# A change to a kernel

A Trainium2 kernel in raw Bass. Each change is traced through the code before it is run; then its result is given, and at the end why.

## The inputs

From the reference program:

~~~python
D_MODEL = 1024
BATCH = 1
SEQ = 512
DEPTH = 1
RWKV_HEADS = 8
RWKV_HEAD = 64
RWKV_WIDTH = RWKV_HEADS * RWKV_HEAD
DECAY_LORA = 64
AAA_LORA = 64
GATE_LORA = 128
RWKV_COLS = 3 * RWKV_WIDTH + DECAY_LORA + AAA_LORA + GATE_LORA
RWKV_SPLITS = [RWKV_WIDTH, 2 * RWKV_WIDTH, 3 * RWKV_WIDTH,
               3 * RWKV_WIDTH + DECAY_LORA, 3 * RWKV_WIDTH + DECAY_LORA + AAA_LORA]
DECAY_SCALE = 0.606531
LN_X_EPS = 64e-5
ATT_HEADS = 8
ATT_HEAD = 64
ATT_WIDTH = ATT_HEADS * ATT_HEAD
ATT_COLS = 3 * ATT_WIDTH
MOBA_BLOCK = 256
MOBA_TOPK = 3
Q_BLOCK = 128
ROPE_THETA = 10000.0
GATE_COLS = 2 * D_MODEL
IN_COLS = RWKV_COLS + ATT_COLS + GATE_COLS
N_GROUPS = 4
EXPERTS_PER_GROUP = 8
N_EXPERTS = N_GROUPS * EXPERTS_PER_GROUP
EXPERT_TOPK = 2
D_EXPERT = D_MODEL // 2
NORM_EPS = 1e-6
NEG_INF = -1e30
kernel_name = 'hybrid_rwkv7_moba_hmoe'
~~~

The reference program's inputs, by name, type and shape:

~~~text
x: float32 [1, 512, 1024]
c: float32 [1, 1024]
w_ada: float32 [1, 1024, 6144]
b_ada: float32 [1, 6144]
ln1_g: float32 [1, 1024]
ln2_g: float32 [1, 1024]
w_in: float32 [1, 1024, 5376]
mu_shift: float32 [1, 1792]
w0: float32 [1, 512]
w_lora_up: float32 [1, 64, 512]
a0: float32 [1, 512]
a_lora_up: float32 [1, 64, 512]
g_lora_up: float32 [1, 128, 512]
k_k: float32 [1, 512]
k_a: float32 [1, 512]
r_k: float32 [1, 8, 64]
lnx_g: float32 [1, 512]
lnx_b: float32 [1, 512]
q_norm_g: float32 [1, 64]
k_norm_g: float32 [1, 64]
w_br_rwkv: float32 [1, 512, 1024]
w_br_moba: float32 [1, 512, 1024]
w_out: float32 [1, 1024, 1024]
w_rg: float32 [1, 1024, 4]
b_rg: float32 [1, 4]
w_re: float32 [1, 1024, 32]
b_re: float32 [1, 32]
w1: float32 [1, 32, 1024, 512]
w3: float32 [1, 32, 1024, 512]
w2: float32 [1, 32, 512, 1024]
~~~

## The kernel

This version passes the check below. Parts that the changes do not touch are left out, as marked.

~~~python
import numpy as np
import concourse.bass as bass
from concourse import mybir
from contextlib import ExitStack
P = 128
SEQ, D = 512, 1024
TT = SEQ // P
KT = D // P
HD = 64
HEADS = 8
W = HEADS * HD
CT = W // P
# ... lines 13 to 24 left out
def shape_constants():
# ... lines 26 to 34 left out
    for n, m in enumerate([1, 2, 4, 8, 16, 32]):
# ... lines 36 to 42 left out
    half = HD // 2
# ... lines 44 to 46 left out
    tiles = lambda a: a.reshape(TT, P, HD).transpose(1, 0, 2).reshape(P, TT * HD)
# ... lines 48 to 56 left out
    parts["centre"] = eye - same / HD
    at, cols = {}, 0
    for k, v in parts.items():
        at[k] = (cols, v.shape[1])
# ... lines 61 to 63 left out
VECS = [("mu_shift", 14)] + [(n, CT) for n in ("w0", "a0", "k_k", "k_a", "r_k", "lnx_g", "lnx_b")] + [("b_ada", 2 * KT), ("ln1_g", KT), ("c", KT)]
VEC_AT = {n: (sum(k for _, k in VECS[:i]), k) for i, (n, k) in enumerate(VECS)}
VEC_COLS = sum(k for _, k in VECS)
def hybrid_layer(nc, A, out):
# ... lines 68 to 71 left out
    with ctx:
# ... lines 73 to 84 left out
        mid_r = sbr("mid_r", [P, 2 * CT * SEQ + TT * 3 * W], f32r)
        tokm_r = sbr("tokm_r", [P, TT, CT, 4, P], f32r)
# ... lines 87 to 92 left out
        bank = [banks[i // 2][:, i % 2, :] for i in range(8)]
# ... lines 94 to 102 left out
        ahat = sb("ahat", [P, CT, SEQ])
        bhat = sb("bhat", [P, CT, SEQ])
        qkv = sb("qkv", [P, TT, 3 * W])
        tokm = sb("tokm", [P, TT, CT, 4, P])
# ... lines 107 to 114 left out
        shift1, scale1 = mod1[:, 0:KT], mod1[:, KT:2 * KT]
        one = small[:, 59:60]
        squares = qkv[:, :, 0:D]
        rstd_rows = bhat[:, 0, :]
        turn_bank = (1, 0, 2, 3, 4, 5, 6, 7)
        ADA_ORDER = [0, 2, 1, 3]
        ada_turn = ADA_ORDER.index
        def ada_rows_of(n):
            t, i = ((2, 2), (2, 3), (3, 2), (3, 1))[ada_turn(n)]
            return tokm[:, t, i, :, :].rearrange("p a b -> p (a b)")
        row_heads = small[:, 56:57]
        warm = hT[:, 0, 0:P]
        xp = [ring[:, 2, i, :] for i in range(8)]
        xs = [mod[:, i, :] for i in range(8)]
        lora_wa = tokm[:, 3, 3, :, :].rearrange("p a b -> p (a b)")
        decay_end = sb("decay_end", [P, CT, NCH])
        decay_end2 = sb("decay_end2", [P, TT, HEADS])
        flat = ring[:, :, :, :].rearrange("p s k n -> p (s k n)")
        def group_part(k, at, n, heads=4):
            return flat[:, 3072 * k + at:3072 * k + at + n].rearrange("p (h n) -> p h n", h=heads)
        NG = 4
        FORMS = [flat[:, 3072 * k:3072 * k + 1024].rearrange("p (f h n) -> p f h n", f=4, h=4) for k in range(NG)]
        INV, INVT = ([group_part(k, at, 256) for k in range(NG)] for at in (1024, 1280))
        PP, XX, WU, HH = ([group_part(k, at, n) for k in range(NG)] for at, n in ((1536, 256), (1792, 256), (2048, 512), (2560, 256)))
        GG, QQ = PP, INV
        HH_OF = [flat[:, 6144 * i:6144 * i + 6144].rearrange("p (g n) -> p g n", g=2)[:, :, 2560:2816] for i in range(2)]
        STATE = xs[0].rearrange("p (h n) -> p h n", h=HEADS)
        DECAYS = mod[:, 1:5, :].rearrange("p a n -> p (a n)").rearrange("p (s h n) -> p s h n", s=TT, h=HEADS)
        gqk = zr[:, 12, 0:2 * HD].rearrange("p (a d) -> p a d", a=2)
        ssq = zr[:, 12, 128:192]
# ... lines 145 to 151 stand in the diff
        rsum = zr[:, 13, 0:2 * P].rearrange("p (b n) -> p b n", b=2)
        NUNIT = HEADS // 2 * TT
        tile_of = lambda u: TT - 1 - u % TT
        ln2_bc = zr[:, 8:10, :].rearrange("p a n -> p (a n)")
        merged = zr
        msc = [zr[:, 12 + i, :] for i in range(2)]
        ada_buf = sb("ada_buf", [P, NADA, 512])
        y_squares = ada_buf[:, 1:5, :]
        gn_rows, gn_inverse, lora_g = ada_buf[:, 0, :], ada_buf[:, 1, :], ada_buf[:, 5, :]
        gates = [ada_buf[:, i, :] for i in (2, 3, 4, 2)]
        first.close()
        NSLOT = 3
        w_ring = keep("w_ring", [P, 5, KT * DE])
        picked = keep("picked", [P, 2, D])
        xT = keep("xT", [P, KT, 2 * SLOTS])
        w_ab = keep("w_ab", [P, KT * DE])
        w_qkv = keep("w_qkv", [P, KT * DE])
        silu_a, hid = (keep(n, [SLOTS, DE]) for n in ("silu_a", "hid"))
        hidT = keep("hidT", [P, 4, SLOTS])
        slot_rows = keep("slot_rows", [SLOTS, NPASS], i32)
        row_weight = keep("row_weight", [SLOTS, NPASS])
        now = keep("now", [P, 2], i32)
        passes = keep("passes", [1, 1 + MAXOV], i32)
        pair_slots = keep("pair_slots", [P, NEXP // 2], i32)
        keep("w_pad", [P, 600 + NPASS - NEXP // 2])
        w_tok = keep("w_tok", [P, 2, KT * DE])
        W1_IN = [w_ab[:, :], w_tok[:, 1, :], w_ring[:, 4, :]]
        W3_IN = [w_tok[:, 0, :], w_ring[:, 1, :], w_qkv[:, :]]
        W2_IN = [w_ring[:, 2, :], w_ring[:, 3, :], w_ring[:, 0, :]]
        w13_view = lambda flat: flat.rearrange("p (k n) -> p k n", k=KT)
        w2_view = lambda flat: flat.rearrange("p (k n) -> p k n", k=4)
# ... lines 183 to 191 left out
        h2T_high = [ap.rearrange("p (k n) -> p k n", k=4) for ap in (
            xT_flat[:, 0:512], xT_flat[:, 512:1024], rt[:, 1024:1536], qkv.rearrange("p t n -> p (t n)")[:, 4096:4608])]
# ... lines 194 to 234 left out
        br_a, br_v, br_mm = sem("br_a"), sem("br_v"), sem("br_mm")
# ... lines 236 to 241 left out
        pt_mm, pt_a, pv_mm, pv_out = sem("pt_mm"), sem("pt_a"), sem("pv_mm"), sem("pv_out")
# ... lines 243 to 277 left out
        gn_mm, gn_v, gn_a = sem("gn_mm"), sem("gn_v"), sem("gn_a")
        w_ada = A["w_ada"].rearrange("b p (k n) -> b p k n", k=KT)
        R0, R1, R2, T0, ZR, QF, MF = 0, 1, 2, 3, 5, 6, 7
        flat_of = {R0: ring[:, 0, :, :].rearrange("p k n -> p (k n)"), R1: ring[:, 1, :, :].rearrange("p k n -> p (k n)"),
                   R2: ring[:, 2, :, :].rearrange("p k n -> p (k n)"), T0: tokm[:, 0:2, :, :, :].rearrange("p t c a b -> p (t c a b)"),
                   ZR: zr[:, 0:KT, :].rearrange("p k n -> p (k n)"), QF: qkv[:, :, :].rearrange("p t n -> p (t n)"), MF: mod[:, :, :].rearrange("p a n -> p (a n)")}
        part_of = {R0: ring_r[:, 0, :, :].rearrange("p k n -> p (k n)"), R1: ring_r[:, 1, :, :].rearrange("p k n -> p (k n)"),
                   T0: tokm_r[:, 0:2, :, :].rearrange("p t c q n -> p (t c q n)"),
                   QF: mid_r[:, 2 * CT * SEQ:], MF: mod_r[:, :, :].rearrange("p a n -> p (a n)")}
# ... lines 287 to 291 left out
        NTH_OF = {(kind, n): sum(w == v for _, _, w in FIRST[:i]) + 1 for i, (kind, n, v) in enumerate(FIRST)}
        Z_N = [256] + [384] * 4
        MIX_AT = {("z", n): KT * sum(Z_N[:n]) for n in range(5)}
        MIX_AT.update({("att", n): KT * (sum(Z_N) + 256 * n) for n in range(6)})
        mix_n = lambda kind, n: Z_N[n] if kind == "z" else 256
        def land(eng, kind, n):
            eng.wait_ge(ring_in[BUF_OF[kind, n]], 16 * NTH_OF[kind, n])
        def first_view(kind, n):
            if kind == "ada":
                return flat_of[BUF_OF[kind, n]].rearrange("p (k n) -> p k n", k=KT)
            return flat_of[BUF_OF[kind, n]][:, 0:KT * mix_n(kind, n)].rearrange("p (k n) -> p k n", k=KT)
        def parts_view(kind, n):
            size, buf = KT * mix_n(kind, n), BUF_OF[kind, n]
            lo = part_of[buf][:, 0:size]
            hi = part_of[buf][:, 4096 - 2048:4096] if kind == "att" else part_of[MF][:, 0:size] if buf == R0 else part_of[T0][:, 0:size] if buf == R1 else part_of[QF][:, 3072:3072 + size]
            return tuple(f.rearrange("p (k n) -> p k n", k=KT) for f in (hi, lo))
        items = []
        blocks_of = lambda name, k: A[name].rearrange("b p (k n) -> b p k n", k=k)
        w_gate = blocks_of("w_gate", KT)
        N_BEFORE_MERGE = len(items)
        for b, name in enumerate(("w_br_rwkv", "w_br_moba")):
            items += [(blocks_of(name, CT)[0], mg_mm, KT * (b + 1))]
            items += [(w_gate[2 * b + j], mg_mm, KT * b + 4 * (j + 1)) for j in range(2)]
        items += [(blocks_of("w_out", KT)[j], out_mm, TT * (j + 1)) for j in range(2)]
        slot_of = [2, 4, 3, 0, 4, 1, 4, 0]
        nth_in_slot = [slot_of[:i].count(v) + 1 + sum(w == v for _, _, w in FIRST) for i, v in enumerate(slot_of)]
        last_in_slot = [max([j for j in range(i) if slot_of[j] == v], default=None) for i, v in enumerate(slot_of)]
        def slot_view(i, k=KT):
            return slot_flat(slot_of[i]).rearrange("p (k n) -> p k n", k=k)
        def slot_flat(v, ring=ring, tokm=tokm):
            return (ring[:, v, :, :].rearrange("p k n -> p (k n)") if v < NRING else
                    tokm[:, (0, 2)[v - NRING]:(2, 4)[v - NRING], :, :, :].rearrange("p t c a b -> p (t c a b)"))
# ... lines 324 to 333 stand in the diff
        Z_CUTS = 2 * 5 + KT + 2 * 6
        z_cut_count = lambda n: 2 * n + (0, 4, KT)[min(n, 2)]
        z_half_count = lambda n, half: ((0, 6), (5, 7))[n][half] if n < 2 else z_cut_count(n) + half
        h_cut_count = lambda k: k + (4 if k >= 4 else 1)
        att_cut_count = lambda n: z_cut_count(5) + 2 * n
        cut_count = lambda n: Z_CUTS + 2 * n + (KT if n == 5 else 0)
        def cut_views(i):
            return tuple(slot_flat(v, ring_r, tokm_r).rearrange("p (k n) -> p k n", k=KT) for v in (CUT[CUT_OF[i]][1], slot_of[i]))
        h_hi, h_lo = x_r[:, :, :], hT_r[:, :, :]
        m_hi, m_lo = hT_r[:, :, :], zr_r[:, 0:KT, :]
        qkv_r = mid_r[:, 2 * CT * SEQ:].rearrange("p (t n) -> p t n", t=TT)
        br_hi = qkv_r[:, :, 0:D]
        y_hi = (zr_r[:, 8:8 + CT, :], qkv_r[:, :, D:D + SEQ])
        y_lo = tuple(mid_r[:, CT * SEQ * b:CT * SEQ * (b + 1)].rearrange("p (k n) -> p k n", k=CT) for b in range(2))
        y_of = (ahat, bhat)
# ... lines 349 to 355 stand in the diff
        ADA_Q = (22, 38, 54, 64)
        block = ctx.enter_context(nc.Block())
        @block.sync
        def _(sp):
            for t in range(TT):
                sp.dma_start(x[:, t, :], A["x"][P * t:P * t + P, :]).then_inc(s_sum[t], 16)
            for kind, n, buf in FIRST:
                if (kind, n) in FREE_FOR:
                    sp.wait_ge(*FREE_FOR[kind, n])
                if kind == "ada":
                    src = w_ada[n]
                else:
                    src = A["w_mix"][:, MIX_AT[kind, n]:MIX_AT[kind, n] + KT * mix_n(kind, n)].rearrange("p (k n) -> p k n", k=KT)
                if (kind, n) == ("ada", 2):
                    sp.dma_start(first_view(kind, n)[:, 0:4, :], src[:, 0:4, :]).then_inc(ring_in[buf], 16)
                    sp.dma_start(first_view(kind, n)[:, 4:KT, :], src[:, 4:KT, :]).then_inc(s_ada2, 16)
                    continue
                sp.dma_start(first_view(kind, n), src).then_inc(ring_in[buf], 16)
                if (kind, n) == ("ada", 3):
                    sp.dma_start(lora_wa[0:64, :], A["w_lora_up"]).then_inc(s_lora_w, 16)
                    sp.dma_start(lora_wa[64:128, :], A["a_lora_up"]).then_inc(s_lora_w, 16)
            sp.wait_ge(att_mm, 12)
            sp.dma_start(lora_g, A["g_lora_up"]).then_inc(s_lora_w, 16)
            def ada_pieces(first, last):
                for q in range(first, last):
                    if q >= NADA:
                        sp.wait_ge(ada_used, q - NADA + 1)
                    n, k = 4 + q // KT, q % KT
                    sp.dma_start(ada_buf[:, q % NADA, :], w_ada[n, :, k, :]).then_inc(ada_ld[q % NADA], 16)
            for i, (src, _, _) in enumerate(items):
                before = last_in_slot[i]
# ... lines 387 to 390 left out
                if i == N_BEFORE_MERGE + 2:
                    sp.wait_ge(gn_done, CT)
# ... lines 393 to 396 left out
                    sp.wait_ge(pv_out, NUNIT)
# ... lines 398 to 405 left out
                dst = slot_view(i)[:, 0:k, 0:n] if n <= 512 else slot_view(i, k)
                sp.dma_start(dst, src).then_inc(ring_in[slot_of[i]], 16)
                if i in (2, 4, 5, 6):
                    at = (2, 4, 5, 6).index(i)
# ... lines 410 to 412 left out
            def load_half(dst, src, half, landed):
                part = slice(2048 * half, 2048 * half + 2048)
                sp.dma_start(dst[:, part], src[:, part]).then_inc(landed, 16)
            def load_w13_parts(e):
                c = e % NSLOT
                for q in range(4):
                    part = slice(1024 * q, 1024 * q + 1024)
# ... lines 420 to 441 left out
            for half, done in enumerate((TT + 3, 2 * TT + 1)):
# ... lines 443 to 457 left out
            for e in (LAST - 1, LAST):
                sp.wait_ge(w2_mm, e - NSLOT + 1)
                landed = w2_part[e - LAST + 1]
                for q in range(len(landed)):
                    part = slice(4096 // len(landed) * q, 4096 // len(landed) * (q + 1))
# ... lines 463 to 482 left out
        mm_at = lambda half, e: len(MM_EVENTS) * half + MM_EVENTS.index(e) + 1
        v_at = lambda half, e: len(V_EVENTS) * half + V_EVENTS.index(e) + 1
        a_at = lambda half, e: len(A_EVENTS) * half + A_EVENTS.index(e) + 1
# ... lines 486 to 493 left out
        def _(act):
# ... lines 495 to 510 left out
            def cut_first(kind, n, half):
                if half == 0:
                    land(act, kind, n)
                ks = slice(4 * half, 4 * half + 4)
# ... lines 515 to 542 left out
            def att_copy(g):
                h, t = g // 2, 2 * (g % 2)
                act.wait_ge(att_mm, g + 1)
                act.activation(qkv[:, t:t + 2, 256 * h:256 * h + 256], bank[4 + g % 3][:, :].rearrange("p (t n) -> p t n", t=2), ACT.Copy).then_inc(att_out, 1)
# ... lines 547 to 639 left out
            for half in range(2):
                for ev in A_EVENTS:
# ... lines 642 to 644 left out
                    for k in range(NG):
# ... lines 646 to 649 left out
                        elif ev == "wu":
                            src, dst = b_[:, :], WU[k]
                        elif ev == "h":
                            src, dst = b_[:, 0:256], HH[k]
                        elif ev == "m5":
# ... lines 655 to 661 left out
                for n in range(4):
                    at = 4 * half + n
                    act.wait_ge(out_y, at + 1)
                    act.activation(y_squares[:, :, CH * at:CH * at + CH], bank[2 * n + 1][:, 0:256].rearrange("p (c t) -> p c t", c=CT), ACT.Square)
                    act.activation(ahat[:, :, CH * at:CH * at + CH], bank[2 * n + 1][:, 0:256].rearrange("p (c t) -> p c t", c=CT), ACT.Copy).then_inc(out_a, 1)
            def turned_qk(i):
                j = QK_ORDER[i]
                act.wait_ge(qk_mm, i + 1)
                act.activation((qT, kT)[j // 4][:, j % 4, :], bank[QK_BANK[i]][:, :], ACT.Copy, scale=(1.0 if j // 4 else -HD ** -0.5)).then_inc(qk_a, 1)
            def gate_out(ct):
                act.wait_ge(gn_mm, GN_MM[f"gate{ct}"])
                if ct == 3:
                    act.wait_ge(gn_done, 1)
                act.activation(gates[ct], bank[GATE_BANK[ct]][:, :], ACT.Copy).then_inc(gn_a, 1)
            for i in range(3):
                turned_qk(i)
            act.wait_ge(gn_mm, GN_MM["squares"])
            act.activation(gn_rows, bank[3][:, :], ACT.Sqrt, bias=eps_x, scale=1.0 / HD).then_inc(gn_a, 1)
            turned_qk(3)
            act.activation(small[:, 57:58], one, ACT.Exp)
            def exps(u):
                i, at = tile_of(u), 8 * (u % 4)
                if u >= 3:
                    act.wait_ge(pt_mm, u - 2)
                act.wait_ge(max_v, u + 1)
                for odd in range(2):
                    act.activation(PROB[u % 3][:, odd, 0:P * (i + 1)], banks[u % 2][:, odd, 0:P * (i + 1)], ACT.Exp, bias=stat[:, at + odd:at + odd + 1],
                                   scale=-1.0, accum_out=stat[:, at + 4 + odd:at + 5 + odd]).then_inc(exp_a, 1)
            def turned_probs(u):
                n = P * (tile_of(u) + 1)
                act.wait_ge(pt_mm, u + 1)
# ... lines 693 to 706 stand in the diff
            def cut_branch_weights(b, q):
                if q == 0:
                    ring_wait(act, br_item(b))
                cut_branch(br_hi[:, :, quarter(q)], slot_view(br_item(b), CT)[:, :, quarter(q)])
            exps(0)
            gate_out(0)
            gate_out(1)
            exps(1)
            for u in range(NUNIT):
                turned_probs(u)
                if u + 2 < NUNIT:
                    exps(u + 2)
                if u in GATE_AT:
                    gate_out(GATE_AT[u])
# ... lines 721 to 728 stand in the diff
            for j in range(2 * KT):
                act.wait_ge(mg_mm, j + 1)
                if j >= 2:
                    act.wait_ge(mg_v, j - 1)
                act.activation(msc[j % 2], bank[2 + j % 2][:, :], ACT.Sigmoid).then_inc(mg_sig, 1)
                if j >= 4 and j % 2 == 0:
                    ada_copy(2 + j // 2)
                if j == 2:
                    act.wait_ge(pv_out, NUNIT)
                    for k in range(CT):
                        cut_branch(y_hi[1][:, k, :], bhat[:, k, :])
                if j == 5:
                    for q in range(2):
                        cut_branch_weights(1, q)
                if j == KT:
                    for q in range(2, 4):
                        cut_branch_weights(1, q)
                if j in CUT_AFTER:
                    cut_item(CUT_AFTER[j])
            ada_copy(10)
            ada_copy(11)
            for k in range(KT):
                act.wait_ge(mg_v, KT + k + 1)
                if k == 0:
                    act.wait_ge(mg_mm, 2 * KT)
                cut_hi(m_hi[:, k, :], merged[:, k, :])
            cut_item(5)
            def half_square(n, t):
                act.wait_ge(x2_done, TT * n + t + 1)
                if n or t:
# ... lines 759 to 824 left out
        def _(pool):
# ... lines 826 to 831 left out
            pool.wait_ge(prep_done, CT)
            pool.wait_ge(lora_mm, 2 * CT)
# ... lines 834 to 836 left out
            heads = lambda ap: ap.rearrange("p (h d) -> p h d", d=HD)
            for i in range(2 * TT):
                t, q = i // 2, heads(qkv[:, i // 2, W * (i % 2):W * (i % 2) + W])
                seq(pool.tensor_tensor(heads(turn_buf), q, q, ALU.mult))
                n = HD // 2
# ... lines 842 to 846 left out
            pool.tensor_scalar(ssq, ssq, 1.0 / HD, NORM_EPS, ALU.mult, ALU.add).then_inc(ssq_qk, 1)
            pool.wait_ge(rstd_qk, 1)
            pool.wait_ge(s_gqk, 32)
            for i in range(2 * TT):
                t, q = i // 2, heads(qkv[:, i // 2, W * (i % 2):W * (i % 2) + W])
                bc = lambda ap: ap.unsqueeze(1).to_broadcast([P, HEADS, ap.shape[1]])
                cos2, sin2 = (bc(const(n)[:, HD * t:HD * t + HD]) for n in ("cos2", "sin2"))
                seq(pool.tensor_tensor(q, q, ssq[:, 8 * i:8 * i + 8].unsqueeze(2).to_broadcast([P, HEADS, HD]), ALU.mult))
                seq(pool.tensor_tensor(q, q, bc(gqk[:, i % 2, :]), ALU.mult))
                half = HD // 2
                t1 = heads(turn_buf)
                pool.tensor_tensor(t1[:, :, 0:half], q[:, :, half:HD], sin2[:, :, 0:half], ALU.mult)
                seq(pool.tensor_tensor(t1[:, :, half:HD], q[:, :, 0:half], sin2[:, :, half:HD], ALU.mult))
# ... lines 860 to 862 left out
            for ct in range(CT):
# ... lines 864 to 867 left out
            for ct in range(CT):
                y_ = ahat[:, ct, :]
                pool.wait_ge(gn_v, 2 + ct + 1)
                pool.wait_ge(gn_a, 1 + ct + 1)
# ... lines 872 to 903 left out
        def _(dve):
# ... lines 905 to 929 left out
            halves = lambda ap: ap.rearrange("p (a b i) -> p a b i", a=2, b=2)
            def mod1_half(b):
                dve.wait_ge(ada_mm, ADA_COLS_AT[2 + b])
                seq(dve.tensor_tensor(halves(mod1)[:, :, b, :], halves(bank[0][:, 0:16])[:, :, b, :], halves(bias1)[:, :, b, :], ALU.add))
                c = slice(4 * b, 4 * b + 4)
# ... lines 935 to 946 left out
            def cut_first(kind, n, half):
                hi_, lo_ = parts_view(kind, n)
                ks = slice(4 * half, 4 * half + 4)
# ... lines 950 to 998 left out
            def hats(ct):
# ... lines 1000 to 1002 left out
                seq(dve.tensor_tensor(bhat[:, ct, :], xp[7], xp[3], ALU.mult))
# ... lines 1004 to 1007 left out
            def ended_forms(ct):
# ... lines 1009 to 1011 left out
                dve.tensor_tensor(chunks(xp[1]), chunks(bhat[:, ct, :]), end, ALU.mult)
# ... lines 1013 to 1060 left out
            def masked_forms(half, k):
                dve.wait_ge(solve_mm[k], mm_at(half, "ab"))
                for odd in range(2):
                    dst = FORMS[k][:, :, odd::2, :].rearrange("p (i f) h n -> p i (f h) n", i=2)
                    dve.tensor_tensor(dst, bank[2 * k + odd][:, :].rearrange("p (i f n) -> p i f n", i=2, f=4), causal, ALU.mult).then_inc(solve_v[k], 1)
                dve.wait_ge(solve_v[k], v_at(half, "mo"))
                dve.tensor_tensor(FORMS[k][:, 0], FORMS[k][:, 0], bc4("eye2"), ALU.add).then_inc(solve_v[k], 1)
            def chunk_decays():
                for half in range(2):
                    for c in range(2):
                        ins = dve.tensor_copy(decay_end2[HD * c:HD * c + HD, :, half::2],
                                              decay_end[HD * half:HD * half + HD, :, c::2].rearrange("p t s -> p s t"))
# ... lines 1073 to 1076 left out
            def next_state(half, n):
                at, to = 4 * half + n, slice(HD * (1 - n % 2), HD * (1 - n % 2) + HD)
# ... lines 1079 to 1088 left out
            def queries_added(half, k):
                a_, sc, g = bank[2 * k], 2 * half + k // 2, k % 2
                dve.wait_ge(solve_mm[k], mm_at(half, "q"))
                for c in range(2):
                    rows, toks = slice(HD * c, HD * c + HD), slice(P * sc + CH * c, P * sc + CH * c + CH)
                    for odd in range(2):
                        ins = dve.tensor_tensor(QQ[k][rows, odd::2, :], f4(a_[rows, 256:512])[:, odd::2, :],
                                                zr[HD * odd:HD * odd + HD, 2 * g:2 * g + 2, toks], ALU.add)
                ins.then_inc(solve_v[k], 1)
            for half in range(2):
                for ev in V_EVENTS[3:-1]:
                    for k in range(NG):
# ... lines 1101 to 1106 left out
                        elif ev == "m0":
                            dve.wait_ge(solve_v[k], v_at(half, "tt"))
                            ins = dve.tensor_tensor(INVT[k], FORMS[k][:, 0], bc4("level0_t"), ALU.mult)
                        elif ev[0] == "p":
                            ins = dve.tensor_tensor(PP[k], f4(b_[:, 0:256]), bc4("level" + ev[1]), ALU.mult)
                        elif ev == "g":
# ... lines 1113 to 1127 left out
                    masked_forms(1, 0)
                    next_state(0, 3)
                    for k in range(1, NG):
                        masked_forms(1, k)
                else:
                    queries_added(1, 0)
                    queries_added(1, 1)
                    next_state(1, 0)
                    queries_added(1, 2)
                    next_state(1, 1)
                    queries_added(1, 3)
                    next_state(1, 2)
            def norm_inverse(half):
                c = slice(256 * half, 256 * half + 256)
                dve.wait_ge(gn_a, 1)
                dve.reciprocal(gn_inverse[:, c], gn_rows[:, c]).then_inc(gn_v, 1)
            def normed(ct):
                dve.wait_ge(gn_mm, GN_MM[f"spread{ct}"])
                dve.scalar_tensor_tensor(ahat[:, ct, :], ahat[:, ct, :], col["lnx_g"][:, ct:ct + 1], bank[7][:, :], ALU.mult, ALU.mult).then_inc(gn_v, 1)
            def row_max(u):
                at = 8 * (u % 4)
                dve.wait_ge(s_mm, u + 1)
                dve.tensor_reduce(stat[:, at:at + 2], banks[u % 2][:, :, 0:P * (tile_of(u) + 1)], AX.X, ALU.min).then_inc(max_v, 1)
            def normalised(u):
                at, n = 8 * (u % 4), P * (tile_of(u) + 1)
                dve.wait_ge(exp_a, 2 * u + 2)
                seq(dve.reciprocal(stat[:, at + 6:at + 8], stat[:, at + 4:at + 6]))
                for odd in range(2):
                    prob = PROB[u % 3][:, odd, 0:n]
                    dve.tensor_scalar(prob, prob, stat[:, at + 6 + odd:at + 7 + odd], None, ALU.mult).then_inc(rsum_v, 1)
# ... lines 1158 to 1174 stand in the diff
            normalised(0)
            norm_inverse(1)
            for u in range(NUNIT):
                if u + 2 < NUNIT:
# ... lines 1179 to 1192 stand in the diff
                if q:
                    dve.wait_ge(ada_used, q)
                else:
                    dve.wait_ge(s_bias2, 16)
                dve.scalar_tensor_tensor(mod[:, n, :], ada_buf[:, q % NADA, :], small[:, 8 + k:9 + k], mod[:, n, :], ALU.mult, ALU.add).then_inc(ada_used, 1)
            for j in range(2 * KT):
                ct = j % KT
                for q in range(4 * j, 4 * j + 4):
                    ada_piece(q)
                dve.wait_ge(mg_sig, j + 1)
                if j < KT:
                    dve.tensor_tensor(merged[:, ct, :], msc[j % 2], bank[j % 2][:, :], ALU.mult).then_inc(mg_v, 1)
                else:
                    seq(dve.tensor_tensor(msc[j % 2], msc[j % 2], bank[j % 2][:, :], ALU.mult))
                    dve.tensor_tensor(merged[:, ct, :], merged[:, ct, :], msc[j % 2], ALU.add).then_inc(mg_v, 1)
                if j == 2:
                    for k in range(CT):
                        cut_branch(y_lo[1][:, k, :], bhat[:, k, :], y_hi[1][:, k, :], 4 + k + 1)
                if j == 5:
                    for q in range(2):
                        cut_branch_weights(1, q)
                if j == KT:
                    for q in range(2, 4):
                        cut_branch_weights(1, q)
                if j in CUT_AFTER:
                    cut_item(CUT_AFTER[j])
            for k in range(KT):
                cut_lo(m_lo[:, k, :], merged[:, k, :], m_hi[:, k, :], cut_count(4) + 2 + k + 1)
            cut_item(5)
            shift2, a2 = (mod[:, i:i + 2, :].rearrange("p a n -> p (a n)") for i in (2, 4))
# ... lines 1223 to 1226 left out
            out_sc = qkv.rearrange("p t n -> p (t n)")[:, 4096:6144].rearrange("p (i n) -> p i n", i=4)
            def residual(j):
# ... lines 1229 to 1232 left out
                elif j == 0:
# ... lines 1234 to 1237 left out
            def norm2(t):
# ... lines 1239 to 1242 left out
                for n in range(2):
                    c = slice(512 * n, 512 * n + 512)
                    dve.scalar_tensor_tensor(h2[:, t, c], h2[:, t, c], ln_stat[:, 12 + t:13 + t], shift2[:, c], ALU.mult, ALU.add).then_inc(h2_v, 1)
            def gained(n, t):
                c = slice(512 * n, 512 * n + 512)
# ... lines 1248 to 1383 left out
            def rows_cut(p):
                for n in range(2):
                    c = slice(512 * n, 512 * n + 512)
# ... lines 1387 to 1435 left out
        def _(pe):
# ... lines 1437 to 1481 left out
            def three_passes(dst, a, b, k, col_a, col_b, nk=KT):
                for n, (i, l) in enumerate(((0, 0), (0, 1), (1, 0))):
                    mm = pe.matmul(dst, a[i][:, k, col_a], b[l][:, k, col_b], start=(k == 0 and n == 0), stop=(k == nk - 1 and n == 2))
                return mm
            def z_part(j, ks):
                item = 0 if j < 2 else 1 + (j - 2) // 3
                at = P * (j if j < 2 else (j - 2) % 3)
                for k in ks:
                    if j == 0:
                        pe.wait_ge(cut_v, h_cut_count(k) + 1)
                    mm = three_passes(z_bank(j)[:, :], parts_view("z", item), (h_hi, h_lo), k, slice(at, at + P), slice(0, SEQ))
                return mm
            def lora(ct):
                for i, rows in enumerate((slice(0, 64), slice(64, 128))):
# ... lines 1496 to 1520 left out
            def att_unit(u):
# ... lines 1522 to 1531 left out
                for k in range(KT):
                    mm = three_passes(bank[4 + g % 3][:, at:at + 256], (h_hi, h_lo), w, k, slice(P * t, P * t + P), slice(0, 256))
# ... lines 1534 to 1589 left out
            pe.wait_ge(prep_done, CT)
            pe.wait_ge(turn_a, TT * CT)
# ... lines 1592 to 1594 left out
            def forms(half, k):
# ... lines 1596 to 1599 left out
                for j in range(2):
                    ct = 2 * (k % 2) + j
                    for f in range(4):
                        for odd, c in ((0, 0), (1, 1), (0, 1), (1, 0)):
                            rows, toks = slice(HD * odd, HD * odd + HD), slice(P * sc + CH * c, P * sc + CH * c + CH)
                            key = (bhat[rows, ct, toks], zr[rows, 4 + ct, toks])[f % 2]
                            query = (ahat[rows, ct, toks], zr[rows, ct, toks])[f // 2]
                            mm = pe.matmul(bank[2 * k + odd][CH * c:CH * c + CH, P * f + CH * j:P * f + CH * j + CH], key, query, start=True, stop=True)
                mm.then_inc(solve_mm[k], 1)
            def solve_step(half, k, ev):
                a_, b_ = bank[2 * k], bank[2 * k + 1]
                sc = 2 * half + k // 2
                for i in range(4):
                    ct, odd = head_of(k, i)
                    hc, at = slice(HD * odd, HD * odd + HD), slice(CH * i, CH * i + CH)
                    for c in range(2):
                        rows = slice(CH * c, CH * c + CH)
# ... lines 1617 to 1619 left out
                        w_, u_ = WU[k][rows, i, 0:HD], WU[k][rows, i, HD:P]
                        if ev == "t0":
                            mm = pe.matmul(a_[rows, at], tt_, const("eye2")[rows, :], start=True, stop=True)
                        elif ev == "x":
                            mm = pe.matmul(b_[rows, at], ak, V_, start=True, stop=True)
                        elif ev[0] == "p":
                            mm = pe.matmul(b_[rows, at], tt_, inv, start=True, stop=True)
                        elif ev[0] == "n":
                            mm = pe.matmul(a_[rows, at], invt, pp, start=True, stop=True)
                        elif ev == "m5":
                            mm = pe.matmul(a_[rows, 256 + CH * i:256 + CH * i + CH], pp, invt, start=True, stop=True)
                        elif ev == "wu":
                            pe.matmul(b_[rows, P * i:P * i + HD], invt, Ah, start=True, stop=True)
                        elif ev == "gh":
# ... lines 1634 to 1636 left out
                    for c in range(2):
                        rows, other = slice(CH * c, CH * c + CH), slice(CH * (1 - c), CH * (1 - c) + CH)
# ... lines 1639 to 1641 left out
                        elif ev == "wu":
                            mm = pe.matmul(b_[rows, P * i + HD:P * i + P], INVT[k][rows, i, :], XX[k][rows, i, :], start=True, stop=True)
                        elif ev == "gh":
                            mm = pe.matmul(b_[other, at], Bt, WU[k][rows, i, HD:P], start=True, stop=False)
                    if ev == "gh":
                        for c in range(2):
                            rows, other = slice(CH * c, CH * c + CH), slice(CH * (1 - c), CH * (1 - c) + CH)
                            mm = pe.matmul(b_[other, at], tokm[rows, sc, ct, 2, hc], tokm[rows, sc, ct, 0, hc], start=False, stop=True)
                mm.then_inc(solve_mm[k], 1)
            def chain(half, n):
                at, c = 4 * half + n, n % 2
                rows, to = slice(HD * c, HD * c + HD), slice(HD * (1 - c), HD * (1 - c) + HD)
                pe.wait_ge(solve_v[n], v_at(half, "q"))
                pe.wait_ge(chain_v, at)
                for k in (2 * (n // 2), 2 * (n // 2) + 1):
                    pe.wait_ge(solve_v[k], v_at(half, "g"))
                    for i in range(4):
                        h = 4 * (k % 2) + i
                        mm = pe.matmul(bank[2 * n][to, HD * h:HD * h + HD], GG[k][rows, i, :], STATE[rows, h, :], start=True, stop=True)
                mm.then_inc(chain_mm, 1)
            def outputs(half, n):
                at, rows = 4 * half + n, slice(CH * (n % 2), CH * (n % 2) + CH)
# ... lines 1664 to 1666 left out
                for k in (2 * (n // 2), 2 * (n // 2) + 1):
                    if at:
                        pe.wait_ge(solve_v[k], v_at(half, "q"))
                    for j in range(2):
                        ct = 2 * (k % 2) + j
                        dst = [bank[2 * n + 1][HD * odd:HD * odd + HD, CH * ct:CH * ct + CH] for odd in range(2)]
                        for odd in range(2):
                            i = 2 * j + odd
                            pe.matmul(dst[odd], WU[k][rows, i, HD:P], FORMS[k][rows, 2, i, :], start=True, stop=False)
                        for odd in range(2):
                            i = 2 * j + odd
                            mm = pe.matmul(dst[odd], tokm[rows, sc, ct, 0, HD * odd:HD * odd + HD], FORMS[k][rows, 3, i, :], start=False, stop=(at == 0))
                        if at:
                            for odd in range(2):
                                i = 2 * j + odd
                                mm = pe.matmul(dst[odd], STATE[rows, 2 * ct + odd, :], QQ[k][rows, i, :], start=False, stop=True)
# ... lines 1683 to 1690 left out
            for half in range(2):
                for ev in MM_EVENTS[1:]:
                    for k in range(NG):
# ... lines 1694 to 1697 left out
                        elif ev == "p1":
                            pe.wait_ge(solve_v[k], v_at(half, "n0"))
                            pe.wait_ge(solve_a[k], a_at(half, "x"))
                        elif ev[0] == "p":
                            pe.wait_ge(solve_a[k], a_at(half, f"nm{int(ev[1]) - 1}"))
                        elif ev == "nm1":
                            pe.wait_ge(solve_v[k], v_at(half, "m0"))
                            pe.wait_ge(solve_v[k], v_at(half, "p1"))
                        elif ev[0] in "nm":
                            pe.wait_ge(solve_v[k], v_at(half, "p" + ev[-1]))
                        elif ev == "wu":
                            pe.wait_ge(solve_a[k], a_at(half, "m5"))
                        elif ev == "gh":
# ... lines 1711 to 1731 left out
            def turn_qk(i):
                j = QK_ORDER[i]
                c0 = W * (j // 4) + P * (j % 4)
                for t in range(TT):
                    if i < 2:
                        pe.wait_ge(rope_done, 2 * t + 1 + j // 4)
                    mm = pe.transpose(bank[QK_BANK[i]][:, P * t:P * t + P], qkv[:, t, c0:c0 + P], ident)
                mm.then_inc(qk_mm, 1)
            def output_gate(ct):
                pe.matmul(bank[GATE_BANK[ct]][:, :], lora_g[:, P * ct:P * ct + P], zr[:, 13, :], start=True, stop=True).then_inc(gn_mm, 1)
            def spread_inverse(ct):
                rows = slice(HD * (ct // 2), HD * (ct // 2) + HD)
                for h in range(2):
                    c = 32 * ct + 16 * h
                    mm = pe.matmul(bank[7][HD * h:HD * h + HD, :], ident[rows, c:c + 1].to_broadcast([HD, HD]), gn_inverse[rows, :], start=True, stop=True)
                mm.then_inc(gn_mm, 1)
            turn_qk(0)
            turn_qk(1)
            pe.wait_ge(out_a, NCH - 1)
            turn_qk(2)
            pe.wait_ge(out_a, NCH)
            for ct in range(CT):
                mm = pe.matmul(bank[3][32 * ct:32 * ct + 32, :], const("head_ones")[:, 48:80], y_squares[:, ct, :], start=True, stop=True)
            mm.then_inc(gn_mm, 1)
            turn_qk(3)
            def scores(u):
                p, i = u // TT, tile_of(u)
                pe.wait_ge(qk_a, 2 * (p + 1))
                if u >= 2:
                    pe.wait_ge(exp_a, 2 * (u - 1))
                n, own = P * i, slice(P * i, P * i + P)
                rows = [slice(HD * odd, HD * odd + HD) for odd in range(2)]
                for odd in range(2):
                    pe.matmul(banks[u % 2][:, odd, own], ident_bf, mask_bf, start=True, stop=False)
                for odd in range(2):
                    mm = pe.matmul(banks[u % 2][:, odd, own], qT[rows[odd], p, own], kT[rows[odd], p, own], start=False, stop=True)
                if i:
                    for odd in range(2):
                        mm = pe.matmul(banks[u % 2][:, odd, 0:n], qT[rows[odd], p, own], kT[rows[odd], p, 0:n], start=True, stop=True)
                mm.then_inc(s_mm, 1)
            def turn_probs(u):
                pe.wait_ge(rsum_v, 2 * u + 2)
                if u:
                    pe.wait_ge(pt_a, u)
                for odd in range(2):
                    for kt in range(tile_of(u) + 1):
                        mm = pe.transpose(banks[2][:, odd, P * kt:P * kt + P], PROB[u % 3][:, odd, P * kt:P * kt + P], ident)
                mm.then_inc(pt_mm, 1)
# ... lines 1780 to 1791 stand in the diff
            scores(1)
            pe.wait_ge(s_lora_w, 48)
            output_gate(0)
            pe.wait_ge(qk_a, 3)
            output_gate(1)
            pe.wait_ge(gn_a, 3)
            for u in range(NUNIT):
                if u + 2 < NUNIT:
                    scores(u + 2)
                turn_probs(u)
                if u:
                    weighted(u - 1)
                if u == 0:
                    pe.wait_ge(qk_a, 4)
                    output_gate(2)
                elif u == 1:
                    pe.wait_ge(gn_a, 4)
                    pe.wait_ge(gn_v, 2)
                    spread_inverse(0)
                elif u == 2:
                    pe.wait_ge(gn_v, 3)
                    spread_inverse(1)
                elif u == 3:
                    pe.wait_ge(gn_v, 4)
                    turn_qk(4)
                elif u == 4:
                    pe.wait_ge(qk_a, 5)
# ... lines 1819 to 1841 stand in the diff
                    pe.wait_ge(gn_done, CT)
                for k in range(CT):
                    mm = three_passes(bank[j % 2][:, :], (br_hi, br_lo(b)), (y_hi[b], y_lo[b]), k, slice(P * ct, P * ct + P), slice(0, SEQ), nk=CT)
                if j == KT - 1:
                    mm.then_inc(br_mm, 1)
            def gate(j):
                b, ct = j // KT, j % KT
                i = N_BEFORE_MERGE + 3 * b + 1 + ct // 4
                pe.wait_ge(cut_v, cut_count(CUT_OF[i]) + 2)
                for k in range(KT):
                    mm = three_passes(bank[2 + j % 2][:, :], cut_views(i), (h_hi, h_lo), k,
                                      slice(P * (ct % 4), P * (ct % 4) + P), slice(0, SEQ))
                mm.then_inc(mg_mm, 1)
            def ada_rows(n):
                pe.wait_ge(ada_used, KT * (n - 3))
                if n >= 8:
                    pe.wait_ge(ada_out, n - 7)
                pe.matmul(bank[4 + n % 4][:, :], one.to_broadcast([P, P]), mod[:, n - 4, :], start=True, stop=True).then_inc(ada_mm, 1)
            for b in range(2):
                project(KT * b)
                project(KT * b + 1)
                for ct in range(KT):
                    if ct >= 2:
                        project(KT * b + ct)
                    gate(KT * b + ct)
                    if ct % 2 and KT * b + ct > 1:
                        ada_rows(3 + (KT * b + ct) // 2)
            ada_rows(11)
            pe.wait_ge(pv_out, NUNIT)
            def turn_h2(t):
                for n in range(2):
# ... lines 1873 to 1889 left out
            def out_part(n, t, ks):
                for k in ks:
                    if n == 0 and t == 0:
                        pe.wait_ge(cut_v, cut_count(4) + 2 + k + 1)
                    mm = three_passes(bank[4 + t][:, :], (m_hi, m_lo), cut_views(len(items) - 2 + n), k, slice(P * t, P * t + P), slice(0, 512))
# ... lines 1895 to 1992 left out
            def first_products(e):
# ... lines 1994 to 1997 left out
                elif e not in IN_PARTS or e == NSLOT:
# ... lines 1999 to 2072 left out
def kernel(**inputs):
# ... lines 2074 to 2088 left out
    blocks = [w_in[:, 3 * W:RW_COLS]] + [_np.concatenate([w_in[:, W * a + P * ct:W * a + P * ct + P] for a in (1, 0, 2)], 1) for ct in range(CT)]
# ... lines 2090 to 2103 left out
~~~

## The check

Each version is built for the chip and then run in the instruction-level simulator with its race detector on. The run must end, and the outputs must be finite and agree with the reference within bounds. A version can fail by a data race, a semaphore race, a deadlock, NaN or inf, wrong values, a read of memory that it has not written, or a refusal by the build. The simulator fills memory that was never written with NaN and refuses most reads of bytes that still belong to an earlier tile.

## Change 1, to the kernel above

~~~diff
--- before.py
+++ after.py
@@ -145,7 +145,7 @@
         rms_qk = zr[:, 12, 192:256]
         stat = zr[:, 12, 256:320]
         qT, kT = (tokm[:, i, :, :, :].rearrange("p c a b -> p c (a b)") for i in range(2))
-        PROB = [flat[:, at:at + 1024].rearrange("p (o n) -> p o n", o=2) for at in (4096, 5120, 0)]
+        PROB = [flat[:, at:at + 1024].rearrange("p (o n) -> p o n", o=2) for at in (4096, 5120, 3072)]
         PROBT = [flat[:, 6144 + 1024 * b:7168 + 1024 * b].rearrange("p (o n) -> p o n", o=2) for b in range(2)]
         pair_masks = zr[:, 12, 320:448].bitcast(bf16)
         ident_bf, mask_bf = pair_masks[:, 0:P], pair_masks[:, P:2 * P]
@@ -324,10 +324,11 @@
         CUT = [(N_BEFORE_MERGE + i, slot, free) for i, slot, free in ((1, 0, 0), (2, 1, 0), (4, 2, KT), (5, 3, KT), (6, 2, KT + 4), (7, 1, 2 * KT))]
         QK_ORDER = (0, 4, 1, 5, 2, 6, 3, 7)
         QK_BANK = (4, 6, 5, 7, 7, 7, 7, 7)
-        QK_AT = {3: 4, 4: 5, 5: 6, 6: 7}
+        QK_AT = {3: 4, 4: 5, 7: 6, 8: 7}
+        BR_ORDER = (0, 2, 1, 3)
         GATE_BANK = (4, 5, 7, 7)
-        GATE_AT = {0: 2, 7: 3}
-        SPREAD_GN_AT = {1: 0, 2: 1, 8: 2, 9: 3}
+        GATE_AT = {0: 2, 5: 3}
+        SPREAD_GN_AT = {1: 0, 2: 1, 6: 2, 9: 3}
         GN_MM = {"squares": 1, "gate0": 2, "gate1": 3, "gate2": 4, "spread0": 5, "spread1": 6, "gate3": 7, "spread2": 8, "spread3": 9}
         CUT_OF = {c[0]: n for n, c in enumerate(CUT)}
         CUT_AFTER = {0: 1, KT - 2: 2, KT + 1: 3, KT + 5: 4}
@@ -349,7 +350,8 @@
         br_item = lambda b: N_BEFORE_MERGE + 3 * b
         br_lo = lambda b: ring_r[:, slot_of[br_item(b)], :, :].rearrange("p k n -> p (k n)").rearrange("p (k n) -> p k n", k=CT)
         quarter = lambda q: slice(256 * q, 256 * q + 256)
-        BR_CUT_AT = (10, 11, 12, 13)
+        BR_CUT_AT = (6, 8, 9, 10)
+        GATE_CUT_AT = 12
         Z_TILES = [12, 13] + [4 * a + ct for ct in range(CT) for a in (1, 0, 2)]
         z_bank = lambda j: bank[(4, 5, 6, 7, 3)[j] if j < 5 else 4 + (j - 5) % 3]
         ADA_LD_AT = [0] * (NADA // 2) + [sum(w == v for _, _, w in FIRST) for v in (ZR, QF, MF)]
@@ -693,14 +695,14 @@
                 if u >= 2:
                     act.wait_ge(pv_mm, u - 1)
                 act.activation(PROBT[u % 2][:, :, 0:n], banks[2][:, :, 0:n], ACT.Copy).then_inc(pt_a, 1)
-            def cut_item(n):
+            def cut_item(n, halves=(slice(0, 4), slice(4, 8))):
                 i, _, free = CUT[n]
                 ring_wait(act, i)
                 if n == 2:
                     act.wait_ge(br_mm, 1)
                 elif free:
                     act.wait_ge(mg_mm, free)
-                for half in (slice(0, 4), slice(4, 8)):
+                for half in halves:
                     cut_hi(cut_views(i)[0][:, half, :], slot_view(i)[:, half, :])
             def cut_branch(dst, src):
                 act.activation(dst, src, ACT.Copy).then_inc(br_a, 1)
@@ -721,8 +723,10 @@
                 if u in QK_AT:
                     turned_qk(QK_AT[u])
                 if u in BR_CUT_AT:
-                    cut_branch_weights(0, BR_CUT_AT.index(u))
-            cut_item(0)
+                    cut_branch_weights(0, BR_ORDER[BR_CUT_AT.index(u)])
+                if u == GATE_CUT_AT:
+                    cut_item(0, (slice(0, 4),))
+            cut_item(0, (slice(4, 8),))
             def ada_copy(n):
                 act.wait_ge(ada_mm, n + 5)
                 act.activation(mod[:, n - 4, :], bank[4 + n % 4][:, :], ACT.Copy).then_inc(ada_out, 1)
@@ -1158,17 +1162,18 @@
             def y_att(u):
                 p, i = u // TT, tile_of(u)
                 dve.wait_ge(pv_mm, u + 1)
-                dve.tensor_copy(bhat[:, p, P * i:P * i + P], bank[6][:, 0:P]).then_inc(pv_out, 1)
-            def cut_item(n):
+                dve.tensor_copy(bhat[:, p, P * i:P * i + P], bank[6][:, P * (u % 2):P * (u % 2) + P]).then_inc(pv_out, 1)
+            def cut_item(n, halves=(0, 1)):
                 i = CUT[n][0]
-                for a, half in enumerate((slice(0, 4), slice(4, 8))):
+                for a in halves:
+                    half = slice(4 * a, 4 * a + 4)
                     cut_lo(cut_views(i)[1][:, half, :], slot_view(i)[:, half, :], cut_views(i)[0][:, half, :], cut_count(n) + a + 1)
             def cut_branch(dst, src, hi_, n):
                 dve.wait_ge(br_a, n)
                 dve.tensor_tensor(dst, src, hi_.bitcast(f32), ALU.subtract).then_inc(br_v, 1)
             def cut_branch_weights(b, q):
                 c = quarter(q)
-                cut_branch(br_lo(b)[:, :, c], slot_view(br_item(b), CT)[:, :, c], br_hi[:, :, c], 8 * b + q + 1)
+                cut_branch(br_lo(b)[:, :, c], slot_view(br_item(b), CT)[:, :, c], br_hi[:, :, c], 8 * b + (q if b else BR_ORDER.index(q)) + 1)
             row_max(0)
             norm_inverse(0)
             row_max(1)
@@ -1179,14 +1184,16 @@
                     row_max(u + 2)
                 if u + 1 < NUNIT:
                     normalised(u + 1)
-                if u - 1 in BR_CUT_AT:
-                    cut_branch_weights(0, BR_CUT_AT.index(u - 1))
                 if u:
                     y_att(u - 1)
+                if u - 1 in BR_CUT_AT:
+                    cut_branch_weights(0, BR_ORDER[BR_CUT_AT.index(u - 1)])
+                if u - 1 == GATE_CUT_AT:
+                    cut_item(0, (0,))
                 if u in SPREAD_GN_AT:
                     normed(SPREAD_GN_AT[u])
             y_att(NUNIT - 1)
-            cut_item(0)
+            cut_item(0, (1,))
             def ada_piece(q):
                 n, k = q // KT, q % KT
                 dve.wait_ge(ada_ld[q % NADA], 16 * (ADA_LD_AT[q % NADA] + q // NADA + 1))
@@ -1780,12 +1787,12 @@
             def weighted(u):
                 p, i = u // TT, tile_of(u)
                 pe.wait_ge(pt_a, u + 1)
-                if u:
-                    pe.wait_ge(pv_out, u)
+                if u >= 2:
+                    pe.wait_ge(pv_out, u - 1)
                 for kt in range(i + 1):
                     for odd in range(2):
                         v = 2 * W + HD * (2 * p + odd)
-                        mm = pe.matmul(bank[6][HD * odd:HD * odd + HD, 0:P], qkv[:, kt, v:v + HD], PROBT[u % 2][:, odd, P * kt:P * kt + P], start=(kt == 0), stop=(kt == i))
+                        mm = pe.matmul(bank[6][HD * odd:HD * odd + HD, P * (u % 2):P * (u % 2) + P], qkv[:, kt, v:v + HD], PROBT[u % 2][:, odd, P * kt:P * kt + P], start=(kt == 0), stop=(kt == i))
                 mm.then_inc(pv_mm, 1)
             scores(0)
             pe.wait_ge(gn_a, 1)
@@ -1819,23 +1826,23 @@
                     turn_qk(5)
                 elif u == 5:
                     pe.wait_ge(qk_a, 6)
+                    output_gate(3)
+                elif u == 6:
+                    pe.wait_ge(gn_a, 5)
+                    spread_inverse(2)
+                elif u == 7:
+                    pe.wait_ge(gn_v, 5)
                     turn_qk(6)
-                elif u == 6:
+                elif u == 8:
                     pe.wait_ge(qk_a, 7)
                     turn_qk(7)
-                elif u == 7:
+                elif u == 9:
                     pe.wait_ge(qk_a, 8)
-                    output_gate(3)
-                elif u == 8:
-                    pe.wait_ge(gn_a, 5)
-                    spread_inverse(2)
-                elif u == 9:
-                    pe.wait_ge(gn_v, 5)
                     spread_inverse(3)
             weighted(NUNIT - 1)
             def project(j):
                 b, ct = j // KT, j % KT
-                pe.wait_ge(br_v, 8 * b + ct // 2 + 1)
+                pe.wait_ge(br_v, 8 * b + (ct // 2 if b else BR_ORDER.index(ct // 2)) + 1)
                 if j >= 2:
                     pe.wait_ge(mg_v, j - 1)
                 if j == 0:
~~~

### Trace

1. Hunks in order.
 - PROB[2]: flat 0..1024 becomes 3072..4096.
 - Schedule tables: QK_AT, new BR_ORDER, GATE_AT, SPREAD_GN_AT.
 - BR_CUT_AT becomes (6, 8, 9, 10), with new GATE_CUT_AT = 12.
 - ACT `cut_item` takes halves; the ACT loop cuts quarters in BR_ORDER and half 0 of gate item 1 at u = 12.
 - DVE: `y_att` reads bank 6 columns 128*(u%2); `cut_item` takes halves; br_a counts follow BR_ORDER; `y_att` moves before the cuts.
 - PE `weighted`: waits pv_out u-1 instead of u and writes 128 columns of bank 6 by parity.
 - PE loop: gate3, spread2, turn 6, turn 7 and spread3 are reordered; `project` waits follow BR_ORDER.

2. PROB[2]. `FORMS` is `flat[:, 3072 * k:3072 * k + 1024]`, so 3072..4096 is FORMS[1]. Could a late `outputs` matmul still read FORMS[1]? The first write is exps(2) on ACT, after `act.wait_ge(max_v, u + 1)` = 3. That needs s_mm 3 from scores(2), which PE issues after all its forms work. The Trainium skill's TensorE page says matmuls start and complete in program order, so the reads are over. The other probability buffers start at 4096 and 5120, and PROBT starts at 6144, so nothing overlaps.

3. Gate cut at u = 12. CUT[0] is (item 1, slot 0). Half 0 is k 0..3 of 512 columns, flat 0..2048; half 1 is 2048..4096. PROB[2] now lies in half 1 only. Its last user is turn_probs(14). ACT's turned_probs(14) waits pt_mm 15 before the loop ends, and half 1 is cut after the loop. Counts: DVE at u = 13 runs `cut_item(0, (0,))`, using cut_count(0)+1, then +2 after its loop; ACT makes them in that order, and `gate` still waits cut_count(0)+2. Closed.

4. Loading of items 0 and 1. ACT now needs item 0 at u = 6 and item 1 at u = 12. The printed `gn_done` wait belongs to item 2, and sp issues items in order, so it cannot hold back 0 or 1. Other lines of sp's load loop are left out, so whether a wait there could cover item 1 stays undecided.

5. Quarters. `br_hi = qkv_r[:, :, 0:D]`, and quarter q covers columns 256q..256q+256, which turn_qk reads.
 - Quarter 0 holds j 0 and 1, turned at i = 0 and 2, before the loop; it is cut at u = 6.
 - Quarter 2 holds j 4 and 5, turned at i = 1 and 3; it is cut at u = 8.
 - Quarter 1 holds j 2 and 3, turned at i = 4 and 6; ACT's turned_qk(6) at u = 7 waits qk_mm 7 and precedes the cut at u = 9.
 - Quarter 3 holds j 6 and 7, turned at i = 5 and 7; turned_qk(7) at u = 8 waits qk_mm 8, before u = 10.
 
 DVE waits br_a 1, 2, 3, 4 for quarters 0, 2, 1, 3, matching ACT. `project` waits for ct//2 = 0, 1, 2, 3 are br_v 1, 3, 2, 4. Each covers its own quarter.

6. Bank 7 order on PE: turn 3; qk_a 4, gate2; gn_a 4, spread0; gn_v 3, spread1; gn_v 4, turn 4; qk_a 5, turn 5; qk_a 6, gate3; gn_a 5, spread2; gn_v 5, turn 6; qk_a 7, turn 7; qk_a 8, spread3. Each wait counts the consumer of the previous content: normed(0) is gn_v 3, normed(2) is gn_v 5, gate_out(3) is gn_a 5. GN_MM gives gate3 7, spread2 8, spread3 9, the issue order.

7. Does that order deadlock?
 - PE u = 5 waits qk_a 6, given by ACT u = 4, whose turned_probs(4) needs pt_mm 5 and whose exps(6) needs scores(6), both PE u = 4.
 - PE u = 6 waits gn_a 5 from ACT u = 5. That follows exps(7), needing scores(7) of PE u = 5, and gate3 of PE u = 5. gate_out(3) also needs gn_done 1, fed through normed(0) at DVE u = 1 and Pool lines partly left out.
 - PE u = 7 waits gn_v 5 from DVE u = 6, which needs spread2 of PE u = 6.
 - PE u = 8 and 9 wait on ACT u = 7 and 8.
 - scores(8) at PE u = 6 needs qk_a 6, and scores(12) at u = 10 needs 8; both are met.
 
 No printed cycle.

8. Bank 6. PE writes `bank[6][HD * odd:HD * odd + HD, P * (u % 2):...]` and DVE reads `bank[6][:, P * (u % 2):P * (u % 2) + P]`. The bytes alternate. For u = 2, weighted waits pv_out 1, so y_att(0) has left columns 0..128. For u = 15 it waits pv_out 14, so y_att(13) has left columns 128..256. Same-byte reuse is ordered. The start flag clears written-bits of the whole bank over the quadrants, but the other half's group has already stopped and PE is in order, so no sum is lost.

9. Same bank, two engines: can weighted(u) run while y_att(u-1) reads? Take u = 5.
 - PE trip 6 runs scores(8), which needs exp_a 12, then turn_probs(6), which needs rsum_v 14, then weighted(5), which needs pt_a 6 and pv_out 4.
 - rsum_v 14 comes from normalised(6) in DVE trip 5. In that trip DVE runs row_max(7), normalised(6), then y_att(4).
 - So y_att(4) comes after the increment PE waits on, and pv_out 4 is only y_att(3).
 - pt_a 6 comes from ACT turned_probs(5), which needs pt_mm 6 and pv_mm 4; neither involves y_att(4). exp_a 12 does not either.
 
 Hence weighted(5), writing columns 128..256, and y_att(4), reading columns 0..128 of bank 6, have no order between them. Both span all four quadrants: odd = 0 writes partitions 0..63, odd = 1 writes 64..127, and DVE reads 128 partitions.

10. The Trainium skill's PSUM page says a TensorE write and a VectorE read in one bank × quadrant collide even at disjoint columns, raise PSUM_COLLISION and can return wrong data. The removed `if u: pv_out, u` was exactly the wait that kept the two apart. Other printed PE writers in this phase switch whole banks (scores by banks[u%2], projections by j%2) or wait for the consumer, as step 6 shows for bank 7.

11. Weighing. Reordering, counts, quarters and PROB[2] close on printed waits; the left-out lines of sp's load loop are a smaller doubt. The one unordered pair is weighted(u) against y_att(u-1) on bank 6, from u = 1 onward. The bytes are disjoint, so a checker that compares bytes alone would let it through with right values; one that works by bank would report it. The forecast is a bank conflict at bank 6, with real uncertainty about that granularity.

Verdict before the run: it fails with a data race (chance of passing: 45 in 100).

### Result

The version failed with a data race.

~~~text
PsumBankConflict: PSUM bank conflict (core 0): DVE READ(banks3) and the earlier PE WRITE(banks3) both use PSUM bank 6, partitions 0-31, and nothing orders them: the earlier instruction is PE instruction #3117 and engine DVE is only synchronized with PE instructions through #3104.
Prior Instruction I-7015 :  PE Matmult wait:S[pt_a]>=2 out=[dt.float32@banks3_set+128:[[1024, 64], [1, 128]]] in=[dt.float32@ring_set+7168:[[12288, 128], [1, 128]], dt.float32@qkv_set+1024:[[6144, 128], [1, 64]]] start_tensor_calc=True stop_tensor_calc=False tile_size=(128, 64) tile_position=(0, 0) 
Current Instruction I-2430 : DVE TensorCopy wait:S[pv_mm]>=1 out=[dt.float32@bhat_set+384:[[2048, 128], [1, 128]]] in=[dt.float32@banks3_set:[[1024, 128], [1, 128]]]  update:S[pv_out]++1
Prior Instruction Traceback:
  File 
~~~

## Trying a fix

Steps 8 to 10 found this. `wait:S[pt_a]>=2` with offset +128 is `weighted(1)`, PE #3117; `wait:S[pv_mm]>=1` is `y_att(0)`; DVE knows PE through #3104. The repair restores `pv_out` u, since both column halves share bank 6 and no whole bank is free.

~~~diff
--- before.py
+++ after.py
@@ -1788,6 +1788,6 @@
                 p, i = u // TT, tile_of(u)
                 pe.wait_ge(pt_a, u + 1)
-                if u >= 2:
-                    pe.wait_ge(pv_out, u - 1)
+                if u:
+                    pe.wait_ge(pv_out, u)
                 for kt in range(i + 1):
                     for odd in range(2):
~~~

`weighted(u)` again follows `y_att(u-1)`, while `pv_mm` orders the other direction, so bank 6 always has one user. No cycle appears: `y_att(u-1)` in DVE trip u needs only `weighted(u-1)` from PE trip u, and now precedes that trip's cuts. The early message may have hidden a later fault: the left-out load waits could still stall the cut at u = 12, or a left-out reader could touch PROB[2]. That is the remaining risk. Chance of passing: 84 in 100.

The patched version passed the check.

The run confirms that restored `pv_out` u ends the bank 6 conflict and that the check finds no second fault behind it; no chip ran it. The patch cures, giving up the overlap of `weighted(u)` with `y_att(u-1)`; the column halves still alternate, but they no longer allow any overlap. "no whole bank is free" is false late in the loop: after `normed(3)`, bank 7 has no printed use until the merge. "needs only `weighted(u-1)`" omits `row_max(u+2)`, which needs `scores(u+2)`.

## Why change 1 failed

The rule, from the message and the Trainium skill's PSUM page, is that two engines must be ordered per bank × quadrant, even on disjoint columns. Before the change, `if u: pe.wait_ge(pv_out, u)` held each `weighted(u)` behind the reader of the previous unit, and `pv_mm` held the reader behind its own writer.

A chip would be harmed too when the two overlap: that page reports error 1004 and wrong data in the reader.

The trace in hindsight. The forecast was right. Step 9 decided it, taking u = 5 by hand, and step 10 supplied the bank × quadrant rule; the message shows the first trip, u = 1.

One number in step 9 is false: "scores(8), which needs exp_a 12", repeated as "exp_a 12 does not either". The code waits `2 * (u - 1)` = 14. The argument survives, since `exps(6)` does not depend on `y_att(4)`.

The result settles the doubt of step 11 about a checker that compares bytes: it works by bank. Step 4 rested on left-out lines, as it said; the patched version does not touch those loads, and its run ended, so they do not hang it.

To carry over. When a PSUM result is double-buffered by column offset and the writer's wait for its reader is loosened by one trip, check whether both halves share a bank and quadrants: accesses of two engines, here a matmul write and a VectorE read, must stay ordered, or the halves need separate banks or separate quadrants.
